# A change to a kernel

A Trainium2 kernel in raw Bass. Each change is traced through the code before it is run; then its result is given, and at the end why.

## The inputs

From the reference program:

~~~python
D_MODEL = 1024
BATCH = 1
SEQ = 1024
DEPTH = 2
N_HEADS = D_MODEL // 128
QK_NOPE_DIM = 64
QK_ROPE_DIM = 32
QK_HEAD_DIM = QK_NOPE_DIM + QK_ROPE_DIM
V_HEAD_DIM = 64
ATTN_WIDTH = N_HEADS * V_HEAD_DIM
Q_LORA_RANK = D_MODEL // 4
KV_LORA_RANK = D_MODEL // 4
ROPE_THETA = 10000.0
Q_BLOCK = 128
FOURIER_WIDTH = D_MODEL // 2
FOURIER_GROUP_DIM = 128
N_FOURIER_GROUPS = FOURIER_WIDTH // FOURIER_GROUP_DIM
N_BRANCHES = 2
NORM_EPS = 1e-6
IN_WIDTH = (Q_LORA_RANK + KV_LORA_RANK + QK_ROPE_DIM + ATTN_WIDTH
            + 2 * FOURIER_WIDTH + N_BRANCHES * D_MODEL)
DEPTH_2 = 1
D_MIX = D_MODEL
ATT_HEADS = 8
ATT_HEAD_DIM = 64
ATT_WIDTH = ATT_HEADS * ATT_HEAD_DIM
KV_LATENT = 128
IDX_HEADS = 8
IDX_DIM = 32
TOPK_MAX = 256
SSM_WIDTH = D_MIX - ATT_WIDTH
GROUP_CH = 16
N_GROUPS = SSM_WIDTH // GROUP_CH
STATE = 64
DT_MIN = 0.001
DT_MAX = 0.1
LN_EPS = 1e-5
RMS_EPS = 1e-6
DEEPNORM_ALPHA = (2 * DEPTH_2) ** 0.25
DEEPNORM_BETA = (8 * DEPTH_2) ** -0.25
def setup_inputs(seed=0):
    out = dict(first_inputs(seed))
    for name, value in second_inputs(seed + 1).items():
        if name != "x":
            out[name + "_2"] = value
    return out
def setup_inputs(seed=0):
    import zlib
    import numpy as np
    out = dict(_drawn_inputs(seed))
    spreads = {}
    factors = {'norm_g': 4.479,
     'q_latent_g': 8.0,
     'kv_latent_g': 8.0,
     'w_uq': 3.597,
     'w_ukv': 3.25,
     'q_head_g': 8.0,
     'k_head_g': 8.0,
     'w_attn_proj': 3.245,
     'b_merge': 8.0,
     'kv_norm_g_2': 8.0,
     'w_uk_2': 3.288,
     'w_uv_2': 2.678,
     'log_dt_2': 64.0,
     'a_re_2': 64.0,
     'a_im_2': 64.0,
     'b_re_2': 64.0,
     'b_im_2': 64.0,
     'c_re_2': 64.0,
     'c_im_2': 64.0,
     'b_glu_2': 64.0,
     'ln_b_2': 5.699}
    for name, (base, spread) in spreads.items():
        noise = np.random.default_rng([zlib.crc32(name.encode()), seed]).standard_normal(out[name].shape)
        drawn = base * np.exp(spread * noise) if base else spread * noise
        out[name] = __import__('jax').numpy.asarray(drawn.astype(out[name].dtype))
    for name, factor in factors.items():
        out[name] = (out[name] * factor).astype(out[name].dtype)
    return out
~~~

## The kernel

This version passes the check below. Parts that the changes do not touch are left out, as marked.

~~~python
from contextlib import ExitStack
import numpy as np
import concourse.bass as bass
from concourse import mybir
ALU = mybir.AluOpType
ACT = mybir.ActivationFunctionType
AX = mybir.AxisListType
F32 = mybir.dt.float32
F32R = mybir.dt.float32r
P = 128
S = 1024
D = 1024
NT = S // P
KD = D // P
L = 2
H = 8
QL = KVL = 256
NOPE, ROPE, VD = 64, 32, 64
QK = NOPE + ROPE
HR = ROPE // 2
AW = H * VD
FW = 512
FG = FW // P
QF = S // 4
DF = QF + 1
EPS = 1e-6
C_PE, C_ZA, C_U, C_ZF = 512, 544, 1056, 1568
C_GA, C_GF = 2080, 3104
H_ACT = 6
N_SPLIT = 8 + 2 * KD
UNITS = H * NT
N_ROWS = KD + 4 + 2 * KD
ROUND = [1 + 2 * NT, 2 * NT, 8, NT, 4 * NT, NT + 1, 8, 0, 8, 8, 8 * KD, 2 * NT]
FIXED = [UNITS // 2, 0, UNITS // 2, 0, UNITS + 1, UNITS + 1, H + 1, 4 * H - 2]
CHUNKS = [(3, "c"), (1, "u"), (2, "up"), (1, "dft"), (1, "zf"), (1, "za")]
CHUNKS += [(4, f"gate{m}") for m in range(KD)] + [(1, "out0"), (1, "out1")]
W_SLOTS = 2
C_COLS = QL + KVL + ROPE
W_DMAS = [sum(n for n, _ in CHUNKS[s::W_SLOTS]) for s in range(W_SLOTS)]
W_TAKES = [sum(n > 0 for n, _ in CHUNKS[s::W_SLOTS]) for s in range(W_SLOTS)]
KVC = 128
IH, ID = 8, 32
TOPK = 256
CH, NG, NST = 16, 32, 64
SW = CH * NG
CL = 8
NC = S // CL
NPAIR = NG // 2
HP = NPAIR // 4
ALPHA = 2 ** 0.25
LN_EPS = 1e-5
MASKED = -3.0e38
TAKEN = -3.4e38
C2_C, C2_GA, C2_U, C2_GS = 512, 936, 1448, 1960
NIDX = C2_GA - C2_C
S5_LOADS = 4 + 2
LATE = [(t, h) for t in (1, 2, 3) for h in range(H)]
LATE += [(t, h) for t in (4, 5, 6) for h in (1, 3, 5, 6, 7) for _ in range(2)]
START = [("x", 0)] + [s for t in range(NT - 1) for s in (("x", t + 1), ("c", t))] + [("c", NT - 1)]
def start_banks(i):
    return (1 + 2 * i) % 8, (2 + 2 * i) % 8
def qk_steps(h):
    return [1, 2, 3, 5] if h == 1 else [NT * (h - 1) + n for n in (-1, 1, 3, 5)]
QK_TURNS = {u: (h, i) for h in range(1, H) for i, u in enumerate(qk_steps(h))}
def turn_bank(h, i):
    return 4 + i if h == 0 else 7
Y_LAST = [6, 6, 2, 3, 4, 5, 6, 7]
def y_parts(m):
    return [(0, 8)] if m < 3 else [(0, 2), (m, 8)] if m < 7 else [(7, 8)]
def y_back(m):
    return 2 * max(0, m - 2) + 2 * (m == 7)
class Banks:
    def __init__(self, full, free):
        self.full, self.free = full, free
        self.n = [1] * 8
    def count(self, b):
        return self.n[b]
    def take(self, b):
        self.n[b] += 1
        return self.n[b] - 1
    def skip(self, n):
        for i in range(n):
            self.n[i % 8] += 1
class Steps:
    def __init__(self, eng, sem):
        self.eng, self.sem, self.n = eng, sem, 0
    def done(self, ins):
        ins.then_inc(self.sem, 1)
        self.n += 1
    def wait(self):
        self.eng.wait_ge(self.sem, self.n)
    def link(self, ins):
        self.done(ins)
        self.wait()
def build(nc, a, out):
    with ExitStack() as ctx:
        def sb(name, shape, dt=F32):
            return ctx.enter_context(nc.sbuf_tensor(name, shape, dt))
        def sb2(name, rounded, shape):
            with nc.sbuf_tensor(name, shape, F32) as plain:
                pass
            return plain, sb(rounded, shape, F32R)
        def sem(name):
            return ctx.enter_context(nc.semaphore(name))
        PS = ctx.enter_context(nc.psum_tensor("PS", [P, 8, 512], F32))
        hT, hHi = sb2("hT", "hHi", [P, KD, S])
        R0, uHi = sb2("R0", "uHi", [P, 8, 1024])
        R1, hLo = sb2("R1", "hLo", [P, 8, 1024])
        R2a, R2aR = sb2("R2a", "R2aR", [P, 4, 1024])
        R2b, R2bR = sb2("R2b", "R2bR", [P, 4, 1024])
        R3a, R3aR = sb2("R3a", "R3aR", [P, 4, 1024])
        R3b, R3bR = sb2("R3b", "R3bR", [P, 4, 1024])
        W, WR = sb2("W", "WR", [P, W_SLOTS, KD * C_COLS])
        ident = sb("ident", [P, P])
        dft_d = sb("dft_d", [P, 2 * P])
        u_mid = sb("u_mid", [P, FG, P])
        cosT = sb("cosT", [P, NT, HR])
        sinT = sb("sinT", [P, NT, HR])
        eps = sb("eps", [P, 1])
        rows = sb("rows", [P, P])
        pT = sb("pT", [P, N_ROWS])
        gq = sb("gq", [P, QK])
        gk = sb("gk", [P, QK])
        ssx = sb("ssx", [P, NT])
        rsx = sb("rsx", [P, NT])
        ssc = sb("ssc", [P, 2 * NT])
        ssh = sb("ssh", [P, 2, NT, H])
        rsh = sb("rsh", [P, 2, NT, H])
        kpe = sb("kpe", [P, NT, ROPE])
        kro = sb("kro", [P, NT, ROPE])
        rt = sb("rt", [P, 4, NT, HR])
        rtp = sb("rtp", [P, 4, NT, HR])
        negm = sb("negm", [P, UNITS])
        sums = sb("sums", [P, 2 * UNITS])
        rsum, rinv = sums[:, 0:UNITS], sums[:, UNITS:2 * UNITS]
        mark = sb("mark", [P, 1])
        epsl = sb("epsl", [P, 1])
        x1 = R1
        xn = [R2a[:, t, :] if t < 4 else R2b[:, t - 4, :] for t in range(NT)]
# ... lines 140 to 144 left out
        V = R3a[:, :, :].rearrange("p a b -> p (a b)").rearrange("p (j c) -> p j c", j=NT)
# ... lines 146 to 157 left out
        PT = [R2b[:, 2, :], R2b[:, 3, :]]
# ... lines 159 to 164 left out
        mT = R0
        yLo = [R2aR[:, k, :] for k in range(4)] + [R3bR[:, k, :] for k in range(4)]
        yHi = [R3aR[:, 2 + j, :] if j < 2 else uHi[:, j, :] for j in range(8)]
        hTmp = [R3aR[:, 2 * (k % 2), :] if k < 4 else R3aR[:, k - 4, :] for k in range(KD)]
        uwHi = [R3bR[:, 2 * i, :].rearrange("p (k c) -> p k c", k=8) for i in range(2)]
        uwLo = [R3bR[:, 2 * i + 1, :].rearrange("p (k c) -> p k c", k=8) for i in range(2)]
        mTmp = [R3aR[:, 2 + i, :] for i in range(2)]
        mHi, mLo = uHi, hHi
# ... lines 173 to 176 left out
        sg = R3a[:, :, :].rearrange("p a b -> p (a b)").rearrange("p (i c) -> p i c", c=512)
        def flat(t):
            return t[:, :, :].rearrange("p a b -> p (a b)")
        r3a, r3b, r2b, hTf = flat(R3a), flat(R3b), flat(R2b), flat(hT)
        xT = hT
        sel, at = [], 0
# ... lines 183 to 194 left out
        U = r0[:, 0:4096].rearrange("p (j c) -> p j c", j=CL)
        U4 = r0[:, 0:4096].rearrange("p (g j c) -> p g j c", g=NG, j=CL)
        Y = U
        UT = r0[:, 4096:8192].rearrange("p (g c) -> p g c", g=NG)
        yT = r0[:, 4096:8192].rearrange("p (k s) -> p k s", k=4)
        y2Hi, y2Lo = uHi[:, 0:4, :], uHi[:, 4:8, :]
        gluHi = [R3bR[:, 2 + i // 2, (i % 2) * 512:(i % 2 + 1) * 512].rearrange("p (k c) -> p k c", k=4)
                 for i in range(4)]
        def glu_weights(w, i):
            m = 4 * (i % 2) + i // 2
            return w[:, 1, 0:4096].rearrange("p (k c) -> p k c", k=4)[:, :, m * P:(m + 1) * P]
# ... lines 206 to 211 left out
        CT = flat(u_mid).rearrange("p (i q c) -> p i q c", i=2, q=NPAIR)
        Bb = rt[:, :, :, :].rearrange("p a b c -> p (a b c)").rearrange("p (i q c) -> p i q c", i=2, q=NPAIR)
        Braw = r3b[:, 1728:2240].rearrange("p (i q c) -> p i q c", i=2, q=NPAIR)
        s5c = gk[:, 0:3 * NPAIR].rearrange("p (i q) -> p i q", i=3)
        apow = kpe[:, :, :].rearrange("p a b -> p (a b)").rearrange("p (i q j) -> p i q j", i=2, q=NPAIR)
        def part(t, lo, f, n=1024):
            return t[:, lo + n * (f % 2):lo + n * (f % 2) + n]
        G = [part(r3b, 0, f).rearrange("p (i q j c) -> p i q j c", i=2, q=HP, j=CL) for f in range(2)]
        st_ = [part(r3b, 0, f).rearrange("p (i q c) -> p i q c", i=2, q=HP) for f in range(2)]
        M1 = [part(r3b, 2048, f).rearrange("p (i q c) -> p i q c", i=2, q=HP) for f in range(2)]
        X = M1
        K16 = [R1[0:CH, 6 + f, :].rearrange("p (g c) -> p g c", g=2 * HP) for f in range(2)]
        rot = [part(r3a, 0, f).rearrange("p (i q c) -> p i q c", i=2, q=HP) for f in range(2)]
        TT = [part(r3a, 2048, f).rearrange("p (g c) -> p g c", g=2 * HP) for f in range(2)]
        ca_re = [part(r2b, 3072, f, 512).rearrange("p (q i c) -> p q i c", q=HP, i=CL) for f in range(2)]
        ca_ni = [x.rearrange("p (q i c) -> p q i c", q=HP, i=CL) for x in
                 (r2a[:, 3584:4096], rtp[:, :, :, :].rearrange("p a b c -> p (a b c)"))]
        mix = R1
        DT = rinv[0:CH, 0:NG]
        dtmp = kro[0:CH, 0:2 * HP, 0:CH]
        vb = [r3b[:, 0:512], r3b[:, 512:1024]]
        gb = [r3b[:, 1024:1536], r3b[:, 1536:2048]]
        kvg = sinT[:, :, :].rearrange("p a b -> p (a b)")
        qT2 = R3a
        wuk = r2b[:, 3072:3584]
        wukT = CT.rearrange("p i q c -> p (i q c)").rearrange("p (m c) -> p m c", m=4)
        wuv = Bb.rearrange("p i q c -> p (i q c)").rearrange("p (h d) -> p h d", h=H)
        qlT = R0
        Pb2 = [r3b[:, 0:1024], r3b[:, 1024:2048]]
        xt = [r3b[:, 2048:3072], r3b[:, 3072:4096]]
        lng, lnb = r3a[:, 0:1024], r3a[:, 1024:2048]
        att = [r3a[:, 2048:2560], r3a[:, 2560:3072]]
        olT = [r3a[:, 3072:3584], r3a[:, 3584:4096]]
        PT2 = [hTf[:, i * 4096:(i + 1) * 4096].rearrange("p (k c) -> p k c", k=NT) for i in range(2)]
        tri = dft_d[:, 0:P]
        ki4 = r3b[:, 2304:2304 + KD * 4 * ID].rearrange("p (k c) -> p k c", k=KD)
        xres = nc.dram_tensor("xres", (S, D), F32, kind="Internal").ap()
        rsums = nc.dram_tensor("rsums", (H, S), F32, kind="Internal").ap()
        full = [sem(f"bank_full{b}") for b in range(8)]
        free = [sem(f"bank_free{b}") for b in range(8)]
        w_in_slot = [sem(f"w_loaded{s}") for s in range(W_SLOTS)]
        w_used = [sem(f"w_used{s}") for s in range(W_SLOTS)]
        s_const = sem("constants_loaded")
        s_xin = [sem(f"x_loaded{t}") for t in range(NT)]
        s_par = sem("parameters_loaded")
        s_xsave = sem("x_saved")
        s_xback = sem("x_reloaded")
        s_init = sem("memsets_done")
        s_std = sem("x_std_ready")
        s_xn = sem("x_normed")
        s_cn = sem("c_normed")
        s_half = sem("folded_once")
        s_fold = sem("folded_twice")
        s_odd = sem("odd_part_copied")
# ... lines 266 to 336 left out
        def unit_chunk(c):
            return 4 + c // 4 if c < 8 else 6 + (c - 8) // 2
        def loaded(eng, l, i):
            s = i % W_SLOTS
            eng.wait_ge(w_in_slot[s], 16 * (l * W_DMAS[s] + sum(n for n, _ in CHUNKS[s:i + 1:W_SLOTS])))
            return s
        def w_tile(eng, l, i, m):
            s = loaded(eng, l, i)
            return W[:, s, 0:4096].rearrange("p (k c) -> p k c", k=8)[:, :, m * P:(m + 1) * P]
        def w_row(eng, l, i, k):
            return W[:, loaded(eng, l, i), k * 512:(k + 1) * 512]
        def unit_weights(eng, l, c):
            if c < 8:
                return w_tile(eng, l, unit_chunk(c), c % 4)
            s = loaded(eng, l, unit_chunk(c))
            return W[:, s, (c % 2) * 1024:(c % 2 + 1) * 1024].rearrange("p (k c) -> p k c", k=8)
        def y_weights(w, l, m, lo, hi):
            return w[:, (6 + m) % W_SLOTS, 2048 + lo * P:2048 + hi * P]
        def y_weights_hi(l, m, lo, hi):
            return WR[:, (6 + m) % W_SLOTS, 3072 + lo * P:3072 + hi * P]
        marks = {}
        block = ctx.enter_context(nc.Block())
        @block.tensor
        def _(pe):
            bk = Banks(full, free)
            pe.wait_ge(s_const, 64)
            pe.wait_ge(s_init, 3)
            def begin(b):
                pe.wait_ge(free[b], bk.take(b))
                return PS[:, b, :]
            def weights(l, i):
                s = i % W_SLOTS
                pe.wait_ge(w_in_slot[s], 16 * (l * W_DMAS[s] + sum(n for n, _ in CHUNKS[s:i + 1:W_SLOTS])))
                return W[:, s, :]
            def k_of(slot):
                return slot[:, 0:4096].rearrange("p (k c) -> p k c", k=8)
            for l in range(L):
                pe.wait_ge(s_par, 96 * l + 96)
                b0 = begin(0)
                pe.transpose(b0[:, 0:P], rows[:, :], ident[:, :]).then_inc(full[0], 1)
                hT_free = []
                for i, (what, t) in enumerate(START):
                    b = start_banks(i)
                    if what == "x":
                        pe.wait_ge(s_xn, l * NT + t + 1)
                        for j in range(2):
                            o = begin(b[j])
                            for k in range(4):
                                f = 4 * j + k
                                mm = pe.transpose(o[:, k * P:(k + 1) * P], xn[t][:, f * P:(f + 1) * P], ident[:, :])
                            mm.then_inc(full[b[j]], 1)
                        hT_free.append((b[1], bk.count(b[1])))
# ... lines 389 to 415 left out
                for t in range(NT):
                    pe.wait_ge(s_cn, l * NT + t + 1)
                    o = begin(t % 8)
                    for k in range(4):
                        mm = pe.transpose(o[:, k * P:(k + 1) * P], c_tok[:, t, k * P:(k + 1) * P], ident[:, :])
                        if t == k == 0:
                            mm.then_inc(w_used[1], 1)
# ... lines 423 to 473 left out
                def qk_turn(h, i):
                    pe.wait_ge(s_stage, l * 2 * H + 2 * h + i // 2 + 1)
                    b = turn_bank(h, i)
                    o = begin(b)
                    for j in range(4):
                        t = 4 * (i % 2) + j
                        mm = pe.transpose(o[:, j * P:(j + 1) * P], stage[:, i // 2, t, :], ident[:, :])
                        if h == i == j == 0:
                            mm.then_inc(w_used[1], 1)
                    mm.then_inc(full[b], 1)
# ... lines 484 to 499 left out
                def p_turn(u):
                    pe.wait_ge(free[2 * (u % 2)], bk.count(2 * (u % 2)))
                    for j in range(2):
                        o = begin(4 + j)
                        for k in range(4):
                            c = 4 * j + k
                            mm = pe.transpose(o[:, k * P:(k + 1) * P], Pb[u % 2][:, c * P:(c + 1) * P], ident[:, :])
                        mm.then_inc(full[4 + j], 1)
                    pt_count.append((bk.count(4), bk.count(5)))
# ... lines 509 to 534 left out
                def follows(c):
                    return 0 < c <= 8 or c % 2 == 1
# ... lines 537 to 560 left out
                o = begin(7)
                pe.transpose(o[:, 0:P], sums[:, :], ident[:, :]).then_inc(full[7], 1)
                for c in range(1, 8):
                    for n in range(2):
# ... lines 565 to 620 left out
            def weights2(i):
                sl = i % W_SLOTS
                pe.wait_ge(w_in_slot[sl], 16 * (L * W_DMAS[sl] + i // W_SLOTS + (3 if sl == 0 else 1)))
                return W[:, sl, :]
            pe.wait_ge(s_xnew, L + 1)
            for t in range(NT):
                for j in range(2):
                    b = (2 * t + j) % 8
                    o = begin(b)
                    for k in range(4):
                        f = 4 * j + k
                        mm = pe.transpose(o[:, k * P:(k + 1) * P], x1[:, t, f * P:(f + 1) * P], ident[:, :])
                    mm.then_inc(full[b], 1)
            x_done = [bk.count(b) for b in range(8)]
# ... lines 635 to 637 left out
            for i in range(3):
                pe.transpose(o[:, i * NPAIR:(i + 1) * NPAIR], prow[0:NPAIR, i, :], ident[0:NPAIR, 0:NPAIR])
            pe.transpose(o[0:CH, 64:64 + NG], drow, ident[0:NG, 0:NG])
            pe.transpose(o[:, P:P + KD], rows[0:KD, :], ident[0:KD, 0:KD]).then_inc(full[0], 1)
            wi = weights2(0)[:, 0:KD * NIDX].rearrange("p (k c) -> p k c", k=KD)
            for b in range(8):
# ... lines 644 to 664 left out
            for i in range(2):
                b = (7 + i) % 8
                o = begin(b)
                for k in range(4):
                    mm = pe.transpose(o[:, k * P:(k + 1) * P], craw[:, 4 * i + k, :], ident[:, :])
                mm.then_inc(full[b], 1)
            marks["C"] = (bk.count(7), bk.count(0))
            def gates(i, last, tiles=range(4)):
                wz = k_of(weights2(i))
                for m in tiles:
                    for n in range(2):
                        b = 2 * m + n
                        o = begin(b)
                        for k in range(KD):
                            mm = pe.matmul(o, wz[:, k, m * P:(m + 1) * P], xT[:, k, n * 512:(n + 1) * 512],
                                           start=(k == 0), stop=(k == 7))
                            if m == n == k == 0 and last is not None:
                                mm.then_inc(w_used[last], 1)
                        mm.then_inc(full[b], 1)
            m1_free = {}
            def s5_kernel(f):
# ... lines 686 to 688 left out
                for i in range(2):
                    o = begin(i)
                    for q in range(HP):
                        mm = pe.transpose(o[:, q * P:(q + 1) * P], G[p][:, i, q, :, :], ident[:, :])
                    mm.then_inc(full[i], 1)
                m1_free[f] = bk.count(1)
# ... lines 695 to 708 left out
            def s5_states(f):
                p = f % 2
                pe.wait_ge(free[1], m1_free[f])
                for i in range(2):
                    o = begin(4 + i)
                    for q in range(HP):
                        for hh in range(2):
                            mm = pe.matmul(o[hh * NST:(hh + 1) * NST, q * NC:(q + 1) * NC],
                                           M1[p][:, i, q, hh * NST:(hh + 1) * NST], UT[:, 2 * (f * HP + q) + hh, :],
                                           start=True, stop=True)
                    mm.then_inc(full[4 + i], 1)
                marks["states", f] = bk.count(5)
# ... lines 721 to 757 left out
            for j in range(2):
                o = begin(j)
                for k in range(4):
                    t = 4 * j + k
                    pe.wait_ge(s2_c, t + 1)
                    mm = pe.transpose(o[:, k * P:(k + 1) * P], c2[:, t, :], ident[:, :])
                mm.then_inc(full[j], 1)
            wu = k_of(weights2(1))
# ... lines 766 to 772 left out
            for b in range(8):
                o = begin(b)
                for k in range(4):
                    g = 4 * b + k
                    mm = pe.transpose(o[:, k * P:(k + 1) * P], r0[:, g * P:(g + 1) * P], ident[:, :])
                    if b == k == 0:
                        mm.then_inc(w_used[1], 1)
# ... lines 780 to 797 left out
            for i in range(CL):
                o = begin(i)
                for k in range(4):
                    mm = pe.transpose(o[:, k * P:(k + 1) * P], Y[:, i, k * P:(k + 1) * P], ident[:, :])
                    if i == k == 0:
                        mm.then_inc(w_used[1], 1)
# ... lines 804 to 825 left out
            for m in range(4):
                mm = pe.transpose(o[:, m * P:(m + 1) * P], wuk[:, m * P:(m + 1) * P], ident[:, :])
                if m == 0:
                    mm.then_inc(w_used[1], 1)
# ... lines 830 to 838 left out
                    pe.matmul(o, wukT[r_, h // 2, :], qT2[r_, h // 2, n * 512:(n + 1) * 512],
                              start=True, stop=True).then_inc(full[b], 1)
            marks["qlat"] = bk.count(0)
            marks["attention"] = list(bk.n)
            def scores2(u):
                t, h = u // H, u % H
                b = 2 * (u % 2)
                if t in (0, 4):
                    pe.wait_ge(free[ql_free[h, t // 4][0]], ql_free[h, t // 4][1])
                if t == 4 and h < 2:
                    pe.wait_ge(free[b + 1], bk.count(b + 1))
                begin(b)
                w = (t + 1) * P
                for n in range((w + 511) // 512):
                    mm = pe.matmul(PS[:, b + n, 0:min(512, w - 512 * n)], qlT[:, h, t * P:(t + 1) * P],
                                   c2T[:, n * 512:min(w, n * 512 + 512)], start=True, stop=True)
                mm.then_inc(full[b], 1)
            def p_turn2(u):
                t = u // H
                pe.wait_ge(free[2 * (u % 2)], bk.count(2 * (u % 2)))
                for j in range(2):
                    if 4 * j > t:
                        continue
                    o = begin(4 + j)
                    for c in range(4 * j, min(4 * j + 4, t + 1)):
                        mm = pe.transpose(o[:, (c % 4) * P:(c % 4 + 1) * P], Pb2[u % 2][:, c * P:(c + 1) * P], ident[:, :])
                    mm.then_inc(full[4 + j], 1)
                pt2[u] = (bk.count(4), bk.count(5))
            def latent_out(t, hg):
                u = H * t + 4 * hg + 3
                pe.wait_ge(free[4], pt2[u][0])
                pe.wait_ge(free[5], pt2[u][1])
                o = begin(6)
                for k in range(t + 1):
                    mm = pe.matmul(o, c2[:, k, :], PT2[hg][:, k, :], start=(k == 0), stop=(k == t))
                mm.then_inc(full[6], 1)
                ol_free[hg] = bk.count(6)
            def att_out(t):
                o = begin(7)
                if t == 0:
                    pe.wait_ge(s2_wv, 16)
                pe.wait_ge(free[6], ol_free[1])
                for h in range(H):
                    mm = pe.matmul(o[:, h * VD:(h + 1) * VD], olT[h // 4][:, (h % 4) * P:(h % 4 + 1) * P], wuv[:, h, :],
                                   start=True, stop=True)
                mm.then_inc(full[7], 1)
            def att_turn(t):
                pe.wait_ge(free[7], bk.count(7))
                o = begin(6)
                for k in range(4):
                    mm = pe.transpose(o[:, k * P:(k + 1) * P], att[t % 2][:, k * P:(k + 1) * P], ident[:, :])
                mm.then_inc(full[6], 1)
                turn_free[0] = bk.count(6)
            def out_half(t, n, half):
                if (n, half) == (1, 0):
                    pe.wait_ge(free[6], turn_free[0])
                    if t == 0:
                        pe.wait_ge(s2_glu, 8)
                wo = k_of(weights2(6 + n)) if t == half == 0 else k_of(W[:, n, :])
                o = begin(6 + n) if half == 0 else PS[:, 6 + n, :]
                for k in range(4 * half, 4 * half + 4):
                    mm = pe.matmul(o, mix[:, k, t * P:(t + 1) * P], wo[:, k, :], start=(k == 0), stop=(k == 7))
                if half == 1:
                    mm.then_inc(full[6 + n], 1)
            pt2, ol_free, turn_free = {}, {}, {}
            scores2(0)
            for u in range(H * NT):
                t, h = u // H, u % H
                if u + 1 < H * NT:
                    scores2(u + 1)
                if h == 5:
                    latent_out(t, 0)
                if t >= 1:
                    if h == 1:
                        latent_out(t - 1, 1)
                    if h == 2:
                        att_out(t - 1)
                    if h == 3:
                        att_turn(t - 1)
                    if h >= 4:
                        out_half(t - 1, 1 - (h - 4) // 2, h % 2)
                p_turn2(u)
            latent_out(NT - 1, 1)
            att_out(NT - 1)
            att_turn(NT - 1)
            for i in range(4):
                out_half(NT - 1, 1 - i // 2, i % 2)
        @block.sync
        def _(sp):
            sp.dma_start(ident[:, :], a["c_ident"]).then_inc(s_const, 16)
            sp.dma_start(dft_d[:, :], a["c_dft_d"]).then_inc(s_const, 16)
            sp.dma_start(cosT[:, :, :], a["c_cos"].rearrange("(t p) c -> p t c", p=P)).then_inc(s_const, 16)
            sp.dma_start(sinT[:, :, :], a["c_sin"].rearrange("(t p) c -> p t c", p=P)).then_inc(s_const, 16)
            def parameters(l):
                for dst, name, n in [(0, "norm_g", KD), (KD, "q_latent_g", 2), (KD + 2, "kv_latent_g", 2)]:
                    sp.dma_start(rows[dst:dst + n, :], a[name][l].rearrange("(k p) -> k p", p=P)).then_inc(s_par, 16)
                sp.dma_start(rows[KD + 4:N_ROWS, :],
                             a["b_merge"][l].rearrange("b (k p) -> (b k) p", p=P)).then_inc(s_par, 16)
                sp.dma_start(gq[:, :], a["q_head_g"][l].partition_broadcast(P)).then_inc(s_par, 16)
                sp.dma_start(gk[:, :], a["k_head_g"][l].partition_broadcast(P)).then_inc(s_par, 16)
            def chunk(l, i):
                n, name = CHUNKS[i]
                if n == 0:
                    return
                s = i % W_SLOTS
                takes = 1 + l * W_TAKES[s] + sum(c[0] > 0 for c in CHUNKS[s:i:W_SLOTS])
                sp.wait_ge(w_used[s], takes)
                slot = W[:, s, 0:4096]
                k512 = slot.rearrange("p (k c) -> p k c", k=8)
                def load(dst, src):
                    sp.dma_start(dst, src).then_inc(w_in_slot[s], 16)
                def win(c0, w=512):
                    return a["w_in"][l, :, c0:c0 + w].rearrange("(k p) c -> p k c", p=P)
                if name == "c":
                    c = W[:, s, :].rearrange("p (k c) -> p k c", k=8)
# ... lines 954 to 1006 left out
            def small(dst, src, q):
                sp.dma_start(dst, src).then_inc(q, 16)
            def load2(i, srcs):
                sl = i % W_SLOTS
                sp.wait_ge(w_used[sl], 1 + L * W_TAKES[sl] + i // W_SLOTS)
                for dst, src in srcs(W[:, sl, 0:4096]):
                    sp.dma_start(dst, src).then_inc(w_in_slot[sl], 16)
            def cols(c0, w):
                return lambda slot: [(slot[:, 0:KD * w].rearrange("p (k c) -> p k c", k=KD),
                                      a["w_in_2"][0, :, c0:c0 + w].rearrange("(k p) c -> p k c", p=P))]
# ... lines 1017 to 1023 left out
            def idx_cols(slot):
                dst = slot[:, 0:KD * NIDX].rearrange("p (k c) -> p k c", k=KD)
                parts, at_ = [], 0
                for c0, w in ((0, KVC), (KVC + IH * ID + ID, IH), (KVC, IH * ID + ID)):
                    parts.append((dst[:, :, at_:at_ + w], a["w_in_2"][0, :, C2_C + c0:C2_C + c0 + w]
                                  .rearrange("(k p) c -> p k c", p=P)))
                    at_ += w
                return parts
# ... lines 1032 to 1056 left out
            for n in range(2):
                load2(6 + n, lambda slot, n=n: [(slot.rearrange("p (k c) -> p k c", k=KD),
                      a["w_out_2"][0, :, n * 512:(n + 1) * 512].rearrange("(k p) c -> p k c", p=P))])
            sp.wait_ge(full[0], marks["qlat"])
            small(lng, a["ln_g_2"][0].partition_broadcast(P), s2_ln)
            small(lnb, a["ln_b_2"][0].partition_broadcast(P), s2_ln)
            sp.wait_ge(s_xsave, 16 * (L + 1))
            for t in range(NT):
                if t >= 2:
                    sp.wait_ge(s2_od[t % 2], 16 * (t // 2))
                small(xt[t % 2], xres[t * P:(t + 1) * P, :], s2_xt[t % 2])
                if t >= 1:
                    sp.wait_ge(s2_o, t)
                    small(out[0, (t - 1) * P:t * P, :], xt[(t - 1) % 2], s2_od[(t - 1) % 2])
            sp.wait_ge(s2_o, NT)
            small(out[0, (NT - 1) * P:, :], xt[(NT - 1) % 2], s2_od[(NT - 1) % 2])
            for i in range(2):
                sp.wait_ge(s2_od[i], 16 * (NT // 2))
        @block.scalar
        def _(act):
            bk = Banks(full, free)
            st = Steps(act, s_act)
            for t in range(NT):
                act.dma_start(x1[:, t, :], a["x"][0, t * P:(t + 1) * P, :]).then_inc(s_xin[t], 16)
            act.wait_ge(s_init, 3)
            def arrive(b):
                act.wait_ge(full[b], bk.take(b) + 1)
                return PS[:, b, :]
            for l in range(L):
                def x_std(t):
                    act.wait_ge(s_xin[t], 16)
                    act.wait_ge(free[t], x_done[t])
                    st.link(act.activation(xn[t], x1[:, t, :], ACT.Square, accum_out=ssx[:, t:t + 1]))
                    act.activation(ssx[:, t:t + 1], ssx[:, t:t + 1], ACT.Sqrt, bias=eps[:, :], scale=1.0 / D
                                   ).then_inc(s_std, 1)
                def rounded_for_u(k):
                    act.activation(uHi[:, k, :], hT[:, k, :], ACT.Copy).then_inc(s_uhi, 1)
                def u_weights(m):
                    if m >= 2:
                        act.wait_ge(s_uwdone, l * 3 + m - 1)
                    act.activation(uwHi[m % 2], w_tile(act, l, 1, m), ACT.Copy).then_inc(s_uwhi, 1)
                x_done = [bk.count(t) for t in range(NT)]
                for t in range(3):
                    x_std(t)
                bk.take(0)
                for i, (what, t) in enumerate(START):
                    b = start_banks(i)
                    if what == "x":
                        for j in range(2):
                            bk.take(b[j])
                        if t == NT - 1:
# ... lines 1108 to 1163 left out
                def qk_copy(h, i):
                    o = arrive(turn_bank(h, i))
                    dst = qkT[h % 2][i // 2]
                    act.activation(dst[:, (i % 2) * 512:(i % 2 + 1) * 512], o, ACT.Copy
                                   ).then_inc(s_qkT, 1)
                def round_h(k):
                    act.activation(hTmp[k], hT[:, k, :], ACT.Copy).then_inc(s_hhi, 1)
                def in_place(k):
                    act.wait_ge(s_hlo, l * KD + k + 1)
                    act.activation(hHi[:, k, :], hT[:, k, :], ACT.Copy).then_inc(s_hin[0], 1)
                def round_weights(c):
                    w = unit_weights(act, l, c)
                    if c >= 2:
                        act.wait_ge(s_wdone, l * N_SPLIT + c - 1)
                    act.activation(wHi[c % 2], w, ACT.Copy).then_inc(s_whi, 1)
# ... lines 1179 to 1261 left out
            def flat_bank(b, lo, hi):
                return PS[:, b:b + 2, :].rearrange("p a c -> p (a c)")[:, lo:hi]
# ... lines 1264 to 1300 left out
            def silu_gates(k0, banks=range(8)):
                for b in banks:
                    o = arrive(b)
                    act.activation(mix[:, k0 + b // 2, (b % 2) * 512:(b % 2 + 1) * 512], o, ACT.Silu
                                   ).then_inc(free[b], 1)
            def s5_kernel(f):
                p = f % 2
                for i in range(2):
                    o = arrive(i)
                    act.activation(M1[p][:, i], o.rearrange("p (q c) -> p q c", q=HP), ACT.Copy).then_inc(free[i], 1)
                for i in range(2):
                    o = arrive(2 + i)
                    act.activation(K16[p][:, i:2 * HP:2, :], o[0:CH, :].rearrange("p (g c) -> p g c", g=HP), ACT.Copy
                                   ).then_inc(free[2 + i], 1)
            def s5_states(f):
                p = f % 2
                act.wait_ge(s2_R, f // 2 + 1)
                for i in range(2):
                    o = arrive(4 + i)
                    act.activation(st_[p][:, i], o.rearrange("p (q c) -> p q c", q=HP), ACT.Copy
                                   ).then_inc(free[4 + i], 1)
            def s5_outputs(f):
                for i in range(2):
                    o = arrive(6 + i)
                    g0 = 2 * HP * f
                    y = Y[:, :, g0 * CH:(g0 + 2 * HP) * CH].rearrange("p i (q h c) -> p h q i c", q=HP, h=2)
                    act.activation(y[:, i], o.rearrange("p (q i c) -> p q i c", q=HP, i=CL), ACT.Gelu_apprx_tanh
                                   ).then_inc(free[6 + i], 1)
# ... lines 1329 to 1361 left out
            def glu_round(i):
                act.activation(gluHi[i % 4], glu_weights(W, i), ACT.Copy).then_inc(s2_gwhi, 1)
# ... lines 1364 to 1395 left out
            def latent_copy(hg):
                o = arrive(6)
                act.activation(olT[hg], o, ACT.Copy).then_inc(free[6], 1)
            def ln_std(t):
                act.wait_ge(s2_r, t + 1)
                st.link(act.activation(r2b[:, 3072:4096], xt[t % 2], ACT.Square, accum_out=rsx[:, t:t + 1]))
                act.activation(rsx[:, t:t + 1], rsx[:, t:t + 1], ACT.Sqrt, bias=epsl[:, :], scale=1.0 / D
                               ).then_inc(s2_sq, 1)
            for u in range(H * NT):
# ... lines 1405 to 1417 left out
                w = (t + 1) * P
                act.activation(Pb2[u % 2][:, 0:w], Pb2[u % 2][:, 0:w], ACT.Exp, scale=-1.0,
                               bias=negm[:, u:u + 1], accum_out=rsum[:, u:u + 1]).then_inc(free[b], 1)
                if h == 5:
# ... lines 1422 to 1426 left out
                if t >= 1 and h == 3:
                    bk.take(6)
                if t >= 1 and h == 5:
                    bk.take(7)
                if t >= 1 and h == 7:
                    bk.take(6)
                if t >= 2 and h == 2:
                    ln_std(t - 2)
            bk.take(4)
            o = arrive(5)
            act.activation(PT2[1][:, 4:8, 3 * P:4 * P], o.rearrange("p (k c) -> p k c", k=4), ACT.Copy
                           ).then_inc(free[5], 1)
            latent_copy(1)
            ln_std(NT - 2)
            ln_std(NT - 1)
        @block.vector
        def _(dve):
            bk = Banks(full, free)
            st = Steps(dve, s_dve)
            for q in (*full, *free, *w_used, s_xnew):
                dve.sem_inc(q, 1)
            dve.memset(eps[:, :], EPS).then_inc(s_init, 1)
            dve.memset(rows[:, :], 0.0).then_inc(s_init, 1)
            dve.memset(u_mid[:, :, :], 0.0).then_inc(s_init, 1)
            dve.wait_ge(s_init, 3)
            dve.wait_ge(s_const, 64)
            def arrive(b):
                dve.wait_ge(full[b], bk.take(b) + 1)
                return PS[:, b, :]
            for l in range(L):
                o = arrive(0)
                dve.tensor_copy(pT[:, :], o[:, 0:N_ROWS]).then_inc(free[0], 1)
                dve.wait_ge(free[0], bk.count(0))
                dve.wait_ge(s_par, 96 * l + 96)
                st.done(dve.tensor_scalar(gq[:, :], gq[:, :], float(QK) ** -0.5, None, ALU.mult))
                def norm(t):
                    dve.wait_ge(s_std, l * NT + t + 1)
                    st.link(dve.reciprocal(rsx[:, t:t + 1], ssx[:, t:t + 1]))
                    dve.tensor_scalar(xn[t], x1[:, t, :], rsx[:, t:t + 1], None, ALU.mult).then_inc(s_xn, 1)
                def u_rest(k):
                    dve.wait_ge(s_uhi, l * KD + k + 1)
                    dve.tensor_tensor(hLo[:, k, :], hT[:, k, :], uHi[:, k, :].bitcast(F32), ALU.subtract
                                      ).then_inc(s_ulo, 1)
                def u_weights_rest(m):
                    w = w_tile(dve, l, 1, m)
                    dve.wait_ge(s_uwhi, l * 4 + m + 1)
                    dve.tensor_tensor(uwLo[m % 2], w, uwHi[m % 2].bitcast(F32), ALU.subtract).then_inc(s_uwlo, 1)
                norm(0)
                for i, (what, t) in enumerate(START):
                    b = start_banks(i)
                    if what == "x":
# ... lines 1478 to 1562 left out
                def head_out(h):
                    dve.wait_ge(free[2], sums_ready[h])
                    st.done(dve.reciprocal(rinv[:, NT * h:NT * h + NT], rsum[:, NT * h:NT * h + NT]))
                    o = arrive(6)
                    dst = oT[VD * (h % 2):VD * (h % 2) + VD, h // 2, :].rearrange("p (a e c) -> p e a c", e=2, c=P)
                    dve.tensor_copy(dst[:, 0], o[0:VD, :].rearrange("p (a c) -> p a c", c=P))
                    dve.tensor_copy(dst[:, 1], o[VD:P, :].rearrange("p (a c) -> p a c", c=P)).then_inc(free[6], 1)
                def qk_rest(h, i):
                    b = turn_bank(h, i)
                    o = arrive(b)
                    at_ = slice((i % 2) * 512, (i % 2 + 1) * 512)
                    dve.wait_ge(s_qkT, l * 4 * H + 4 * h + i + 1)
                    dve.tensor_tensor(qkT_lo[h % 2][i // 2][:, at_], o,
                                      qkT[h % 2][i // 2][:, at_].bitcast(F32), ALU.subtract).then_inc(free[b], 1)
                def rest_of_h(k):
                    dve.wait_ge(s_hhi, l * KD + k + 1)
                    dve.tensor_tensor(hLo[:, k, :], hT[:, k, :], hTmp[k].bitcast(F32), ALU.subtract
                                      ).then_inc(s_hlo, 1)
# ... lines 1581 to 1607 left out
                def rest(c):
                    w = unit_weights(dve, l, c)
                    dve.wait_ge(s_whi, l * N_SPLIT + c + 1)
                    dve.tensor_tensor(wLo[c % 2], w, wHi[c % 2].bitcast(F32), ALU.subtract).then_inc(s_wlo, 1)
# ... lines 1612 to 1633 left out
                def m_rest(k):
                    dve.wait_ge(s_mhi, l * KD + k + 1)
                    dve.tensor_tensor(mLo[:, k, :], mT[:, k, :], mTmp[k % 2].bitcast(F32), ALU.subtract
                                      ).then_inc(s_mlo, 1)
                def w_out_rest(i):
                    w = w_row(dve, l, 14 + i // KD, i % KD)
                    dve.wait_ge(s_ohi, l * 2 * KD + i + 1)
                    dve.tensor_tensor(woLo[i % 4], w, woHi[i % 4].bitcast(F32), ALU.subtract).then_inc(s_olo, 1)
                def whole(j, n):
                    ns = slice(n * 512, (n + 1) * 512)
                    x = (oT if j < 4 else fT)[:, j % 4, ns]
                    st.done(dve.tensor_tensor(x, yLo[j][:, ns].bitcast(F32), yHi[j][:, ns].bitcast(F32), ALU.add))
# ... lines 1646 to 1723 left out
            def v(name):
                if name not in names:
                    names[name] = scr[:, next(slot), :]
                return names[name]
            def ts(out_, in_, a1, a2, op0, op1=None):
                st.link(dve.tensor_scalar(out_, in_, a1, a2, op0, op1) if op1 is not None else
                        dve.tensor_scalar(out_, in_, a1, None, op0))
            def stt(out_, in0, c, in1, op0, op1):
                st.link(dve.scalar_tensor_tensor(out=out_, in0=in0, scalar=c, in1=in1, op0=op0, op1=op1))
            def tt(out_, in0, in1, op):
                st.link(dve.tensor_tensor(out_, in0, in1, op))
            ROUNDER = 1.5 * 2.0 ** 23
# ... lines 1736 to 1839 left out
            def wide(x):
                return x.unsqueeze(2).broadcast_to([P, NPAIR, CH])
# ... lines 1842 to 1879 left out
            def select(t, part=range(TOPK // 8)):
                for _ in part:
                    st.link(dve.max(m8, sel[t]))
                    st.link(dve.match_replace(sel[t], m8, sel[t], TAKEN))
                if TOPK // 8 - 1 not in part:
                    return
                ts(sel[t], sel[t], TAKEN, MASKED, ALU.is_gt, ALU.mult)
# ... lines 1887 to 1914 left out
            def att_norm(t):
                dve.wait_ge(free[2], sums2[t])
                st.link(dve.reciprocal(rinv[:, H * t:H * t + H], rsum[:, H * t:H * t + H]))
                o = arrive(7)
                dve.tensor_tensor(att[t % 2].rearrange("p (h d) -> p h d", h=H), o.rearrange("p (h d) -> p h d", h=H),
                                  rinv[:, H * t:H * t + H].unsqueeze(2).broadcast_to([P, H, VD]), ALU.mult
                                  ).then_inc(free[7], 1)
            def att_gate(t):
                o = arrive(6)
                m = mix[:, 0:4, t * P:(t + 1) * P]
                dve.tensor_tensor(m, m, o.rearrange("p (k c) -> p k c", k=4), ALU.mult).then_inc(free[6], 1)
# ... lines 1926 to 1942 left out
            def layer_norm(t):
                x = xt[t % 2]
                dve.wait_ge(s2_ln, 32)
                dve.wait_ge(s2_sq, t + 1)
                st.link(dve.reciprocal(rsx[:, t:t + 1], rsx[:, t:t + 1]))
                stt(x, x, rsx[:, t:t + 1], lng, ALU.mult, ALU.mult)
                dve.tensor_tensor(x, x, lnb, ALU.add).then_inc(s2_o, 1)
            def turned(u):
                t, h = u // H, u % H
                n = min(4, t + 1)
                o = arrive(4)
                if t >= 4:
                    bk.take(5)
                dve.tensor_copy(PT2[h // 4][:, 0:n, (h % 4) * P:(h % 4 + 1) * P],
                                o[:, 0:n * P].rearrange("p (k c) -> p k c", k=n)).then_inc(free[4], 1)
            sums2 = {}
            for u in range(H * NT):
# ... lines 1960 to 1965 left out
                if u >= 2:
                    bp = 2 * (u % 2)
                    dve.wait_ge(full[4 + (((u - 2) // H) >= 4)], bk.count(4 + (((u - 2) // H) >= 4)))
                dve.tensor_tensor_reduce(Pb2[u % 2][:, 0:w], PS[:, b:b + 2, :].rearrange("p a c -> p (a c)")[:, 0:w],
                                         sel[t], -1.0, 3.4e38, ALU.add, ALU.min, negm[:, u:u + 1]).then_inc(s2_nm, 1)
                if u >= 1:
# ... lines 1972 to 1985 left out
                    if h == 4:
                        layer_norm(t - 2)
                if t >= 1:
                    if h == 1:
                        bk.take(6)
                    if h == 2:
                        att_norm(t - 1)
                    if h == 3:
                        att_gate(t - 1)
                    if h == 6:
                        residual(t - 1, 1)
            turned(H * NT - 1)
            residual(NT - 2, 0)
            bk.take(6)
            att_norm(NT - 1)
            att_gate(NT - 1)
            layer_norm(NT - 2)
            residual(NT - 1, 1)
            residual(NT - 1, 0)
            layer_norm(NT - 1)
        @block.gpsimd
        def _(pool):
            bk = Banks(full, free)
            st = Steps(pool, s_pool)
            q3 = q_tok.rearrange("p t (h c) -> p t h c", h=H)
            pool.wait_ge(s_const, 64)
            for l in range(L):
                for n in ROUND[:7]:
                    bk.skip(n)
                h2 = S // 2
                pool.wait_ge(s_half, l + 1)
                pool.tensor_tensor(fold[:, :, 0, :], once[:, :, 0:QF], once[:, :, h2:QF:-1], ALU.add)
                pool.tensor_tensor(fold[:, :, 1, :], once[:, :, 0:QF], once[:, :, h2:QF:-1], ALU.subtract)
                for e, op in ((2, ALU.subtract), (3, ALU.add)):
                    pool.tensor_tensor(fold[:, :, e, 1:QF], once[:, :, h2 + 1:h2 + QF], once[:, :, S - 1:h2 + QF:-1], op)
                pool.memset(fold[:, :, 2, 0:1], 0.0)
                pool.tensor_copy(fold[:, :, 3, 0:1], once[:, :, h2 + QF:h2 + QF + 1])
                pool.tensor_copy(u_mid[:, :, 0:1], once[:, :, QF:QF + 1]).then_inc(s_fold, 1)
                pool.wait_ge(s_hrs, l + 1)
                qs, ks = stage[:, 0, :, 0:QK], stage[:, 1, :, 0:QK]
                pool.memset(stage[:, :, :, QK:P], 0.0)
                x1p, x2p = qs[:, :, NOPE:NOPE + HR], qs[:, :, NOPE + HR:QK]
                def over(gain, n):
                    return gain.unsqueeze(1).broadcast_to([P, NT, n])
                for h in range(H):
                    rq = rsh[:, 0, :, h:h + 1]
                    rk = rsh[:, 1, :, h:h + 1]
                    if h == 1:
                        pool.wait_ge(full[4], bk.count(4))
                        pool.wait_ge(full[5], bk.count(5))
                    elif h >= 2:
# ... lines 2037 to 2070 left out
            def mul(o, x, y):
                st.done(pool.tensor_tensor(o, x, y, ALU.mult))
            def add(o, x, y, op=ALU.add):
                return pool.tensor_tensor(o, x, y, op)
# ... lines 2075 to 2110 left out
            def skip(f):
                p = f % 2
                if f >= 1:
                    pool.wait_ge(s2_K, f)
                pool.wait_ge(free[3], marks["kernel", f])
                gs = slice(2 * HP * f, 2 * HP * (f + 1))
                st.link(pool.tensor_tensor(dtmp, ident[0:CH, 0:CH].unsqueeze(1).broadcast_to([CH, 2 * HP, CH]),
                                           DT[:, gs].unsqueeze(2).broadcast_to([CH, 2 * HP, CH]), ALU.mult))
                add(K16[p][:, :, 0:CH], K16[p][:, :, 0:CH], dtmp).then_inc(s2_K, 1)
            def rotations(f):
                R, T = (x[:, 0:2048].rearrange("p (f i q c) -> p f i q c", f=2, i=2, q=HP) for x in (r3a, r3b))
                R0_, R1_, W0, W1 = R[:, :, 0], R[:, :, 1], T[:, :, 0], T[:, :, 1]
                def first(i):
                    return s5c[:, i, f * HP:(f + 2) * HP].rearrange("p (f q) -> p f q", f=2).unsqueeze(3)
# ... lines 2125 to 2155 left out
            def rotate(f):
                p = f % 2
                R = rot[p]
# ... lines 2159 to 2208 left out
            def glu_rest(i):
                pool.wait_ge(s2_gwhi, i + 1)
                pool.tensor_tensor(glu_weights(WR, i), glu_weights(W, i), gluHi[i % 4].bitcast(F32), ALU.subtract
                                   ).then_inc(s2_gwlo, 1)
# ... lines 2213 to 2225 left out
def tables():
# ... lines 2227 to 2231 left out
    def angle(freq):
        return 2 * np.pi * (i * freq % S).astype(np.float64) / S
# ... lines 2234 to 2238 left out
    return {
        "c_ident": np.eye(P, dtype=f),
        "c_cos": np.cos(ang.astype(np.float64)).astype(f), "c_sin": np.sin(ang.astype(np.float64)).astype(f),
        "c_tri": np.where(np.arange(P)[None] <= np.arange(P)[:, None], 0, MASKED).astype(f),
# ... lines 2243 to 2245 left out
def kernel(**inputs):
# ... lines 2247 to 2250 left out
    for name, v in {**inputs, **tables()}.items():
        v = np.ascontiguousarray(v)
        arrays[f"in_{name}"] = v
        a[name] = nc.dram_tensor(f"in_{name}", v.shape, mybir.dt.from_np(v.dtype), kind="ExternalInput").ap()
    out = nc.dram_tensor("out_0", (1, S, D), F32, kind="ExternalOutput").ap()
# ... lines 2256 to 2259 left out
~~~

## The check

Each version is built for the chip and then run in the instruction-level simulator with its race detector on. The run must end, and the outputs must be finite and agree with the reference within bounds. A version can fail by a data race, a semaphore race, a deadlock, NaN or inf, wrong values, a read of memory that it has not written, or a refusal by the build. The simulator fills memory that was never written with NaN and refuses most reads of bytes that still belong to an earlier tile. The race detector takes semaphore waits and drains, with what follows from them, as order. Queue order serves between TensorE's matmuls and transposes, except in the row-tile case below; on another engine it does not order a compute instruction's write after an earlier compute instruction's read, whatever the distance. It also counts as data races, when nothing orders them, two engines on one PSUM bank and 32-partition quadrant, reads included; two matmuls from different row tiles of one tiling mode into one bank and quadrant; and two Pool instructions in which different Q7 cores both read or both write the same 16 partitions, the cores being counted from each operand's start partition. A wait on an engine's compute instruction covers its earlier compute instructions. Most reads of SBUF or PSUM bytes last written under another tensor's name are refused, padding included.

## Change 1, to the kernel above

~~~diff
--- before.py
+++ after.py
@@ -111,7 +111,7 @@
         R3a, R3aR = sb2("R3a", "R3aR", [P, 4, 1024])
         R3b, R3bR = sb2("R3b", "R3bR", [P, 4, 1024])
         W, WR = sb2("W", "WR", [P, W_SLOTS, KD * C_COLS])
-        ident = sb("ident", [P, P])
+        ident, identR = sb2("ident", "identR", [P, P])
         dft_d = sb("dft_d", [P, 2 * P])
         u_mid = sb("u_mid", [P, FG, P])
         cosT = sb("cosT", [P, NT, HR])
@@ -237,6 +237,8 @@
         wukT = CT.rearrange("p i q c -> p (i q c)").rearrange("p (m c) -> p m c", m=4)
         wuv = Bb.rearrange("p i q c -> p (i q c)").rearrange("p (h d) -> p h d", h=H)
         qlT = R0
+        r3bR = flat(R3bR)
+        Pb2R = [r3bR[:, 0:1024], r3bR[:, 1024:2048]]
         Pb2 = [r3b[:, 0:1024], r3b[:, 1024:2048]]
         xt = [r3b[:, 2048:3072], r3b[:, 3072:4096]]
         lng, lnb = r3a[:, 0:1024], r3a[:, 1024:2048]
@@ -359,7 +361,7 @@
         @block.tensor
         def _(pe):
             bk = Banks(full, free)
-            pe.wait_ge(s_const, 64)
+            pe.wait_ge(s_const, 65)
             pe.wait_ge(s_init, 3)
             def begin(b):
                 pe.wait_ge(free[b], bk.take(b))
@@ -861,7 +863,7 @@
                         continue
                     o = begin(4 + j)
                     for c in range(4 * j, min(4 * j + 4, t + 1)):
-                        mm = pe.transpose(o[:, (c % 4) * P:(c % 4 + 1) * P], Pb2[u % 2][:, c * P:(c + 1) * P], ident[:, :])
+                        mm = pe.transpose(o[:, (c % 4) * P:(c % 4 + 1) * P].bitcast(F32R), Pb2R[u % 2][:, c * P:(c + 1) * P], identR[:, :])
                     mm.then_inc(full[4 + j], 1)
                 pt2[u] = (bk.count(4), bk.count(5))
             def latent_out(t, hg):
@@ -1079,6 +1081,8 @@
             for t in range(NT):
                 act.dma_start(x1[:, t, :], a["x"][0, t * P:(t + 1) * P, :]).then_inc(s_xin[t], 16)
             act.wait_ge(s_init, 3)
+            act.wait_ge(s_const, 64)
+            act.activation(identR[:, :], ident[:, :], ACT.Copy).then_inc(s_const, 1)
             def arrive(b):
                 act.wait_ge(full[b], bk.take(b) + 1)
                 return PS[:, b, :]
@@ -1449,7 +1453,7 @@
             dve.memset(rows[:, :], 0.0).then_inc(s_init, 1)
             dve.memset(u_mid[:, :, :], 0.0).then_inc(s_init, 1)
             dve.wait_ge(s_init, 3)
-            dve.wait_ge(s_const, 64)
+            dve.wait_ge(s_const, 65)
             def arrive(b):
                 dve.wait_ge(full[b], bk.take(b) + 1)
                 return PS[:, b, :]
@@ -2008,7 +2012,7 @@
             bk = Banks(full, free)
             st = Steps(pool, s_pool)
             q3 = q_tok.rearrange("p t (h c) -> p t h c", h=H)
-            pool.wait_ge(s_const, 64)
+            pool.wait_ge(s_const, 65)
             for l in range(L):
                 for n in ROUND[:7]:
                     bk.skip(n)
~~~

### Trace

1. The diff, in order.
 - `ident = sb(...)` becomes `ident, identR = sb2("ident", "identR", [P, P])`: two names, F32 and F32R, for one [128, 128] buffer.
 - New views `r3bR = flat(R3bR)` and `Pb2R`, two [128, 1024] F32R slices beside `Pb2`.
 - TensorE's first wait on `s_const` goes from 64 to 65.
 - In `p_turn2`, the transposes into banks 4 and 5 read `Pb2R` and `identR`, with the output bitcast to F32R.
 - ScalarE gains a wait `s_const >= 64` and `act.activation(identR[:, :], ident[:, :], ACT.Copy).then_inc(s_const, 1)`.
 - VectorE's and GpSimd's first waits on `s_const` go from 64 to 65.

2. What `sb2` allocates. It opens `with nc.sbuf_tensor(name, shape, F32) as plain: pass`, which releases the plain tensor at once, then allocates `sb(rounded, shape, F32R)` for the life of the kernel. The rounded tensor takes the address just given up, so `ident` and `identR` are the same 512 bytes per partition. Both dtypes are 4 bytes wide. The footprint is the same as for one `ident`, so space is not in question.

3. Can the semaphore count reach 65, and by one route only? SP issues four loads on `s_const`: `c_ident`, `c_dft_d`, `c_cos`, `c_sin`, each +16, which makes 64. ScalarE waits for 64 and then adds 1, so the total is 65. Before the ScalarE copy the value cannot pass 64. A value of 64 therefore needs every piece of all four loads, and 65 needs the copy as well. The Trainium skill's DMA page says that only the full 16 of a load means all of its data has landed; the full sum of four loads satisfies that here. In the printed lines no different set of increments can meet either wait.

4. Do the moved waits close a cycle? ScalarE issues its eight x loads and waits `s_init >= 3`. VectorE's first three memsets that raise `s_init` stand before its wait for 65, and that wait comes after `dve.wait_ge(s_init, 3)`. SP's four loads are its first instructions and wait on nothing. So `s_init` reaches 3, `s_const` reaches 64, the copy completes, 65 arrives, and TensorE, VectorE and GpSimd go on. There is no cycle.

5. Is the copy itself ordered and legal? It reads `ident` after the load and writes the same bytes, element on element, in one ScalarE instruction with equal patterns. ScalarE may read and write SBUF. Values 0 and 1 survive any rounding. At that moment the bytes were last written under `ident` by SP's DMA, and the read is under `ident`. Other engines touch them only after 65. This instruction raises no fault.

6. Who reads `ident` afterwards, and under which name were the bytes last written? After `s_const` is 65, the last write to these bytes is the activation into `identR`. The first later TensorE use, at l = 0, is
 `pe.transpose(b0[:, 0:P], rows[:, :], ident[:, :])`.
 It waits for 65, for `s_par >= 96`, and for bank 0 free. By the wait at 65 it certainly comes after the copy. Its third operand is `ident`, still the plain F32 name. No hunk rewrites this line, and no printed line writes `ident` again.

7. Does the passing code show the same crossing, which would mean the rule does not bite? `u_rest` reads `uHi[:, k, :].bitcast(F32)` rather than `R0`. `rest(c)` uses `wHi[c % 2].bitcast(F32)`, and `whole` uses `yLo[j][:, ns].bitcast(F32)`. Where a buffer is converted in place, as in `act.activation(hHi[:, k, :], hT[:, k, :], ACT.Copy)`, the read is under the name of the bytes' previous contents, and the write is under the new one. `glu_rest` likewise reads `glu_weights(W, i)` and writes `glu_weights(WR, i)`. These lines keep reader and last writer under one name by means of bitcasts. The check states outright that most reads of bytes last written under another tensor's name are refused. The read in step 6 is such a read: the bytes are `identR`'s and the operand names `ident`.

8. Is that certain on every schedule? The wait at 65 forces the copy before TensorE's first transpose. Bank 0's `free` starts at 1 through VectorE's `sem_inc`, and `begin(0)` waits for 1. No order of the engines lets the transpose run before the copy. The later uses behave alike, among them the `xn[t]` transposes, `c_tok`, `stage`, `Pb`, `sums`, and GpSimd's `ident[0:CH, 0:CH]` in `skip`.

9. `Pb2R`, the opposite crossing. For u = 0, VectorE writes `Pb2[0][:, 0:128]` by `tensor_tensor_reduce`, and ScalarE rewrites it by `act.activation(Pb2[u % 2][:, 0:w], ..., ACT.Exp, ...)`; both write under `R3b`. TensorE waits `free[0]`, which that activation raises, and then reads `Pb2R[0][:, 0:128]`, under `R3bR`. Order is kept: u = 31 (t = 3) uses slot 1 with columns 0 to 511, and u = 63 uses slot 1 with all 1024 and banks 4 and 5. Yet each of these reads takes bytes last written as `R3b` under the name `R3bR`. The writes are F32, so nothing in the printed lines rounds these values for the F32R read.

10. Operand legality of the new transpose. The Trainium skill's PSUM page has transposes write the input dtype uncast, and the output is bitcast to F32R, 4 bytes, so a [128, 128] block still fills 512 bytes of the bank. Input and identity are both F32R. Banks 4 and 5 and their semaphores are unchanged. Whether the builder also demands that a producer of an F32R operand be rounded is not shown. `identR` has such a producer, while `Pb2R`'s bytes come from F32 writes. This leaves a smaller possibility of a refusal at build.

11. Weighing. The semaphore arithmetic, the startup order and the copy hold. Two name crossings remain: `ident` read after `identR` was written, certain and at TensorE's first instruction, and `Pb2R` read after `Pb2` was written, late. The first should stop the run with a refused read of bytes that belong to another tensor. A builder check on F32R inputs is the main rival. The forecast is a failure by a refused read.

Verdict before the run: it reads memory that it has not written, or goes out of bounds (chance of passing: 6 in 100).

### Result

The version read memory that it had not written, or went out of bounds.

~~~text
RuntimeError: Attempt to read data for sbuf tensor ident (id: 22) accessed memory that's potentially conflicting with
  - identR (line 98, 
~~~

## Trying a fix

Step 6 found it: the message, cut after `line 98`, names `ident` (id 22) as read and `identR` as conflicting. Readers need a bitcast of `identR`; a separate 512-byte tensor would overrun 208 KiB. Step 9's crossing in `Pb2R` is taken out by having the Exp write under that name.

~~~diff
--- before.py
+++ after.py
@@ -112,5 +112,6 @@
         R3b, R3bR = sb2("R3b", "R3bR", [P, 4, 1024])
         W, WR = sb2("W", "WR", [P, W_SLOTS, KD * C_COLS])
-        ident, identR = sb2("ident", "identR", [P, P])
+        ident_in, identR = sb2("ident", "identR", [P, P])
+        ident = identR[:, :].bitcast(F32)
         dft_d = sb("dft_d", [P, 2 * P])
         u_mid = sb("u_mid", [P, FG, P])
@@ -928,5 +929,5 @@
         @block.sync
         def _(sp):
-            sp.dma_start(ident[:, :], a["c_ident"]).then_inc(s_const, 16)
+            sp.dma_start(ident_in[:, :], a["c_ident"]).then_inc(s_const, 16)
             sp.dma_start(dft_d[:, :], a["c_dft_d"]).then_inc(s_const, 16)
             sp.dma_start(cosT[:, :, :], a["c_cos"].rearrange("(t p) c -> p t c", p=P)).then_inc(s_const, 16)
@@ -1083,5 +1084,5 @@
             act.wait_ge(s_init, 3)
             act.wait_ge(s_const, 64)
-            act.activation(identR[:, :], ident[:, :], ACT.Copy).then_inc(s_const, 1)
+            act.activation(identR[:, :], ident_in[:, :], ACT.Copy).then_inc(s_const, 1)
             def arrive(b):
                 act.wait_ge(full[b], bk.take(b) + 1)
@@ -1421,5 +1422,5 @@
                 act.wait_ge(s2_nm, u + 1)
                 w = (t + 1) * P
-                act.activation(Pb2[u % 2][:, 0:w], Pb2[u % 2][:, 0:w], ACT.Exp, scale=-1.0,
+                act.activation(Pb2R[u % 2][:, 0:w], Pb2[u % 2][:, 0:w], ACT.Exp, scale=-1.0,
                                bias=negm[:, u:u + 1], accum_out=rsum[:, u:u + 1]).then_inc(free[b], 1)
                 if h == 5:
~~~

The load and the copy's input use the plain name, and every later `ident` resolves to `identR`. The Exp reads VectorE's F32 bytes in place and writes exactly the columns that TensorE reads as `Pb2R`. Counts and space stay the same. The risks are rounding of the attention weights against the bounds, a left-out reader of `Pb2`, and a build rule for the F32R transpose or its PSUM output. A pass is more likely than not. Chance of passing: 77 in 100.

The patched version passed the check.

The run confirms that the `ident` fault is gone and the F32R transposes stay. On a chip, where the patched version was not run, the `ident` hunks leave bytes and order unchanged, so they only quiet the check. The message names only `ident` and `identR`, and the crossing in `Pb2R` rests on the printed lines. The Exp hunk makes F32R the attention weights' output dtype.

## Why change 1 failed

The deciding rule is the check's: most reads of bytes last written under another tensor's name are refused, this one of `ident` among them. Before the change, `ident` was one `sb` tensor with no second name, so its only name was always the last writer's. A chip would not be harmed by this fault: by the code, the old read takes the same 4-byte elements at the same address, zeros and ones, after the wait for 65.

The trace in hindsight. The forecast was right. Step 6 decided it, and step 8 rightly shows that no schedule avoids this read.

Step 9's crossing in `Pb2R` follows from the printed lines; the failing run stopped on `ident`, and the patched version writes the Exp under `Pb2R`. Step 10's possible refusal at build did not come: the failing version, with `Pb2R`'s bytes from F32 writes, was built and stopped only at the refused read in the simulator.

The counts 64 and 65 hold on recount. Step 9 took `b` in ScalarE's `.then_inc(free[b], 1)`, and `w` in VectorE's write, from left-out lines; the forecast does not rest on them.

To carry over. When a buffer gains a second tensor name over the same bytes and an instruction rewrites it under the new name, check every later read for the last writer's name or a bitcast of it, since most reads under another name are refused. Order and equal values do not satisfy this check.
